# A change to a kernel

A Trainium2 kernel in raw Bass. Each change is traced through the code before it is run; then its result is given, and at the end why.

## The inputs

From the reference program:

~~~python
D_MODEL = 2048
BATCH = 1
SEQ = 1024
DEPTH = 1
DEC_BATCH = 8
DEC_SEQ = 1
PAST_LEN = 1024
PAGE_SIZE = 128
N_META = 16
POOL_WINDOWS = (2, 4, 8, 16)
N_POOL_GROUPS = len(POOL_WINDOWS)
POOL_W = D_MODEL // 2
POOL_GROUP = POOL_W // N_POOL_GROUPS
POOL_PAD = max(POOL_WINDOWS) - 1
ATTN_W = D_MODEL // 2
HEAD_DIM = 128
N_HEADS = ATTN_W // HEAD_DIM
N_KV_HEADS = 2
GQA_GROUP = N_HEADS // N_KV_HEADS
N_IDX_HEADS = 16
IDX_DIM = 64
TOPK_MAX = 256
Q_BLOCK = 128
D_MIX = POOL_W + ATTN_W
SPLIT_WIDTHS = (POOL_W, POOL_W, N_HEADS * HEAD_DIM, N_KV_HEADS * HEAD_DIM, N_KV_HEADS * HEAD_DIM,
                ATTN_W, N_IDX_HEADS * IDX_DIM, IDX_DIM, N_IDX_HEADS)
D_IN_PROJ = sum(SPLIT_WIDTHS)
RMS_EPS = 1e-6
kernel_name = 'hymba_pool_dsa_alibi_step'
_drawn_inputs = setup_inputs
def setup_inputs(seed: int = 0) -> dict:
    key = jax.random.key(seed)
    ks = jax.random.split(key, 14)
    n_pages = PAST_LEN // PAGE_SIZE
    n_used = DEC_BATCH * n_pages
    n_phys = n_used + max(1, n_used // 4)
    nrm = jax.random.normal
    page_table = jax.random.permutation(ks[0], n_phys)[:n_used].reshape(DEC_BATCH, n_pages).astype(jnp.int32)
    return {
        'x_prompt': nrm(ks[1], (BATCH, SEQ, D_MODEL), jnp.float32),
        'x_sample': nrm(ks[2], (DEC_BATCH, DEC_SEQ, D_MODEL), jnp.float32),
        'cache_k': nrm(ks[3], (DEPTH, n_phys, PAGE_SIZE, N_KV_HEADS, HEAD_DIM), jnp.float32),
        'cache_v': nrm(ks[4], (DEPTH, n_phys, PAGE_SIZE, N_KV_HEADS, HEAD_DIM), jnp.float32),
        'cache_idx_k': nrm(ks[5], (DEPTH, n_phys, PAGE_SIZE, IDX_DIM), jnp.float32),
        'state_pool': nrm(ks[6], (DEPTH, DEC_BATCH, POOL_PAD, POOL_W), jnp.float32),
        'page_table': page_table,
        'meta_tokens': nrm(ks[7], (N_META, D_MODEL), jnp.float32),
        'norm_g': 1.0 + 0.1 * nrm(ks[8], (DEPTH, D_MODEL), jnp.float32),
        'w_in': nrm(ks[9], (DEPTH, D_MODEL, D_IN_PROJ), jnp.float32) * D_MODEL ** -0.5,
        'w_pool': nrm(ks[10], (DEPTH, N_POOL_GROUPS, POOL_GROUP, POOL_GROUP), jnp.float32) * POOL_GROUP ** -0.5,
        'pool_scale': 1.0 + 0.1 * nrm(ks[11], (DEPTH, POOL_W), jnp.float32),
        'w_out': nrm(ks[12], (DEPTH, D_MIX, D_MODEL), jnp.float32) * D_MIX ** -0.5,
        'final_norm_g': 1.0 + 0.1 * nrm(ks[13], (D_MODEL,), jnp.float32),
    }
def setup_inputs(seed=0):
    import zlib
    import numpy as np
    out = dict(_drawn_inputs(seed))
    spreads = {}
    factors = {}
    for name, (base, spread) in spreads.items():
        noise = np.random.default_rng([zlib.crc32(name.encode()), seed]).standard_normal(out[name].shape)
        drawn = base * np.exp(spread * noise) if base else spread * noise
        out[name] = jnp.asarray(drawn.astype(out[name].dtype))
    for name, factor in factors.items():
        out[name] = (out[name] * factor).astype(out[name].dtype)
    return out
~~~

## The kernel

This version passes the check below. Parts that the changes do not touch are left out, as marked.

~~~python
from contextlib import ExitStack
import concourse.bass as bass
import numpy as np
from concourse import mybir
F32 = mybir.dt.float32
F32R = mybir.dt.float32r
I32 = mybir.dt.int32
ALU = mybir.AluOpType
ACT = mybir.ActivationFunctionType
AX = mybir.AxisListType
D = 2048
META, SEQ, NSAMP = 16, 1024, 8
L = META + SEQ
T = L + NSAMP
NTILE = -(-T // 128)
TAIL = L - 128 * (NTILE - 1)
POOLW, GROUP, PAD = 1024, 256, 15
HEADS, KVH, HD = 8, 2, 128
IH, ID = 16, 64
PAST, PAGE, NPAGES = 1024, 128, 8
# ... lines 21 to 26 left out
KT = D // 128
HALF = KT // 2
NMAIN = C_QI // 128
NQI = IH * ID // 128
NOUT = D // 128
# ... lines 32 to 36 left out
BANK = 512
# ... lines 38 to 41 left out
NPROB = 3
FIRST_TOPK = TOPK // 128
TOPK_TILES = list(range(FIRST_TOPK, NTILE))
ROUNDS = TOPK // 8
def rows_of(i):
    return 128 if i < NTILE - 1 else TAIL
def cols_of(i):
# ... lines 49 to 58 stand in the diff
    p = np.arange(128)
    c[:, K_ID:K_ID + 128] = np.eye(128)
    c[:, K_S:K_S + L] = np.arange(L)[None]
    for i in range(NTILE):
# ... lines 63 to 69 stand in the diff
    for g in range(4):
        w = 2 << g
# ... lines 72 to 75 left out
def build(nc, io):
    xp, xs_, ck, cv, cik = (io[n] for n in ("x_prompt", "x_sample", "cache_k", "cache_v", "cache_idx_k"))
    state, ptab, meta = io["state_pool"], io["page_table"], io["meta_tokens"]
    norm_g, w_in, w_pool, pscale = io["norm_g"], io["w_in"], io["w_pool"], io["pool_scale"]
    w_out, fin_g, consts = io["w_out"], io["final_norm_g"], io["consts"]
    proj = nc.dram_tensor("proj_scratch", (DIN, T), F32, kind="Internal").ap()
    mixt = nc.dram_tensor("mix_scratch", (D, T), F32, kind="Internal").ap()
# ... lines 83 to 90 left out
    with ExitStack() as top:
        def sem(name):
            return top.enter_context(nc.semaphore(name))
        def sb(name, shape, dt=F32, ctx=top):
            return ctx.enter_context(nc.sbuf_tensor(name, shape, dt))
        ps = top.enter_context(nc.psum_tensor("ps", [128, 8, BANK], F32))
        psf = ps[:, :, :].rearrange("p b c -> p (b c)")
        cst = sb("cst", [128, K_S])
        ident = cst[:, K_ID:K_ID + 128]
        pages = sb("pages", [1, NSAMP * NPAGES], I32)
        with ExitStack() as c1:
            wslot = sb("wslot", [128, 4, NPAGES, KVH * HD], F32, c1)
        wraw = sb("wraw", [128, 4, HALF, 128])
# ... lines 104 to 109 stand in the diff
            pts = sb("pts", [128, 2, BANK], F32, c1)
            with ExitStack() as c2:
                vslot = sb("vslot", [128, 3, NPAGES, KVH * HD], F32, c2)
            qin = sb("qin", [128, 2, HEADS, 128], F32, c1)
# ... lines 114 to 129 stand in the diff
        with ExitStack() as c1:
            late = sb("late", [128, 2 * KT, T], F32, c1)
        ahi = sb("ahi", [128, KT, T], F32R)
        alo = sb("alo", [128, KT, T], F32R)
        with ExitStack() as c1:
# ... lines 135 to 140 left out
        stage = sb("stage", [128, 2, T])
        with ExitStack() as c1:
            with ExitStack() as c2:
                fh6 = sb("fh6", [128, 6, D], F32, c2)
            with ExitStack() as c2:
                orow = sb("orow", [128, 4, T], F32, c2)
# ... lines 147 to 171 left out
        with ExitStack() as c1:
# ... lines 173 to 177 left out
            pt = sb("pt", [128, 2, T], F32, c1)
            with ExitStack() as c2:
                pz = sb("pz", [128, 2, T], F32, c2)
            ulast = sb("ulast", [128, POOLW // 128, PAD + NSAMP], F32, c1)
# ... lines 182 to 187 stand in the diff
            osb = sb("osb", [128, 2, 4, 128], F32, c1)
            knew = sb("knew", [128, KVH, NSAMP], F32, c1)
# ... lines 190 to 202 stand in the diff
        SOFF = {i: sum(keys_of(j) for j in TOPK_TILES if j < i) for i in TOPK_TILES}
        vin = wraw[:, 0:2, :, :].rearrange("p g k n -> p g (k n)")
        relua = wraw[:, 2:4, :, :].rearrange("p g k n -> p (g k n)")
        def score_of(i):
            return score[:, SOFF[i]:SOFF[i] + keys_of(i)]
        S = {}
        for name in ("cst_in", "g_in", "x_in0", "x_in1", "x_in2", "x_sq", "x_rms", "x_sqrt", "x_scaled", "x_scaled_rest",
# ... lines 210 to 213 left out
                     "kvtok_kept0", "kvtok_kept1", "kv_out", "kv_turned", "gated", "o_stored0", "o_stored1",
                     "pv_mm", "vnew_in", "sv_used", "so_copied", "so_turned", "ck_in0", "ck_in1", "cv_in0", "cv_in1", "cv0_in4",
                     "cv0_in5", "cv0_in6", "cv0_in7", "cv1_in4", "cv1_in5", "cv1_in6", "cv1_in7",
                     "sgated", "os_stored", "o_in0", "o_in1", "o_in2", "o_in3", "o_hi", "o_lo",
# ... lines 218 to 225 stand in the diff
                     "wcol_in", "ikn_in", "maxed", "taken", "outs"):
            S[name] = sem(name)
        block = top.enter_context(nc.Block())
        B_MAIN = 1 + NQI
        B_OUT = B_MAIN + NMAIN
        WIDTH0 = ID + IH
        def parity(n):
            return 1 - n % 2
        def uses(n):
            return (n + 1) // 2 if n % 2 else n // 2 + 1
# ... lines 236 to 251 left out
        def load_block(q, n, src, width=128, i=None, guard=True):
            for s in range(2):
                load_half(q, n, s, src, width, 0 if i is None else i, guard)
# ... lines 255 to 263 left out
        def split_lo(dve, n, s, width=128, i=None):
            p = pair(n)
            add = 0 if i is None else 4 * i
# ... lines 267 to 362 left out
        def load_index_keys(q, j, half):
# ... lines 364 to 370 left out
            for b in range(2):
                for k, page in enumerate(page_ids(q, 2 * j + b, first, NPAGES // 2)):
                    q.dma_start((iload0, iload1)[j % 2][:, first + k, b, :], cik[0, bass.ds(page, 1), :, :].rearrange("o s d -> (o s) d")
                                ).then_inc(S[f"ik{half}_in{j % 2}"], 16)
# ... lines 375 to 377 left out
        def final_rows(t):
            if t < 6:
# ... lines 380 to 390 stand in the diff
                q.dma_start(dst[:, first + k, :], src[0, bass.ds(page, 1), :, :, :].rearrange("o s d e -> (o s) (d e)")
# ... lines 392 to 403 stand in the diff
        def quarter(i, r):
            nb = i + 1
            return range(r * nb // 4, (r + 1) * nb // 4)
        def evacuate(act, n, width=128, i=None, func=None, first=False, stored=True, scale=1.0):
# ... lines 408 to 410 left out
            if not first and stored:
                act.wait_ge(S[f"stored{p}"], 16 * (uses(n) - 1) + 16 * add1)
            f = func or ACT.Copy
            b = 3 * pair(n)
            if 1 <= n <= NQI:
                nc.scalar.activation(stage[:, p, RANKED:T].rearrange("p (c t) -> p c t", c=2),
                                     ps[:, b:b + 2, 0:RANKED_CHUNKS[0][1]], f, scale=scale).then_inc(S["evac"], 1)
# ... lines 418 to 424 left out
            nc.scalar.activation(stage[0:width, p, 700:T], ps[0:width, b + 2, 0:T - 700],
                                 f, scale=scale).then_inc(S["evac"], 1)
        def store_block(act, n, dst, width=128, i=None):
# ... lines 428 to 431 left out
            act.dma_start(dst[:, t0:T], stage[0:width, p, t0:T]).then_inc(S[f"stored{p}"], 16)
        ATILES = [8, 7, 6, 5, 4, 3, 2, 1, 0]
        AUNITS = [(i, g) for i in ATILES for g in range(KVH)]
        NHEAD = 4 * len(AUNITS)
        LAG = 7
        def back_blocks(k):
            if k < LAG or k >= NHEAD + LAG:
                return []
            v, r = divmod(k - LAG, 4)
            return [(v, j) for j in quarter(AUNITS[v][0], r)]
        def qbuf(u):
# ... lines 443 to 452 stand in the diff
            return sum(i + 1 for i, _ in AUNITS[:u])
        def dist_of(i):
            if i in SOFF:
                return score_of(i)
            return dist01[:, 128 * (i * (i + 1) // 2):128 * (i * (i + 1) // 2) + keys_of(i)]
        def page_ids(q, b, first=0, count=NPAGES):
            at = b * NPAGES + first
# ... lines 460 to 463 left out
        def _(sp):
            sp.dma_start(cst[:, :], consts[:, 0:K_S]).then_inc(S["cst_in"], 16)
# ... lines 466 to 580 left out
            for n in (B_OUT - 2, B_OUT - 1):
                sp.wait_ge(S[f"stored{parity(n)}"], 16 * uses(n))
# ... lines 583 to 586 left out
            for kv, name in ((0, "k"), (1, "v")):
                cols = slice(kv * KVH * HD, (kv + 1) * KVH * HD)
                sp.dma_start(io[f"new_{name}_prompt"][0, 0, 0:full].rearrange("(t p) g d -> p t (g d)", p=128),
                             kvtok[:, 0:NTILE - 1, cols]).then_inc(S["kv_out"], 16)
                sp.dma_start(io[f"new_{name}_prompt"][0, 0, full:L].rearrange("t g d -> t (g d)"),
                             kvtok[0:TAIL, NTILE - 1, cols]).then_inc(S["kv_out"], 16)
                sp.dma_start(io[f"new_{name}_sample"][0, :, 0].rearrange("b g d -> b (g d)"),
# ... lines 594 to 601 stand in the diff
                r = rows_of(i)
                sp.dma_start(mixt[POOLW + 512 * g:POOLW + 512 * g + 512, 128 * i:128 * i + r]
                             .rearrange("(h p) t -> p h t", p=128),
                             osb[:, u % 2, :, 0:r]).then_inc(S[f"o_stored{u % 2}"], 16)
                if g == 0 and u // KVH + 3 < NTILE:
# ... lines 607 to 628 stand in the diff
            for k in range(4, KT):
                if k == POOLW // 128:
                    with nc.allow_non_contiguous_dma(reason="32-byte rows"):
                        sp.wait_ge(S["sgated"], 1)
                        sp.dma_start(mixt[POOLW:D, L:T].rearrange("(h p) t -> p h t", p=128), osamp[:, :, :]
                                     ).then_inc(S["os_stored"], 16)
                    sp.wait_ge(S["os_stored"], 16)
# ... lines 636 to 642 stand in the diff
            for t in range(3):
                load_early_x(t)
            def load_late_x(u):
                c = slice(128 * (u % NOUT), 128 * (u % NOUT) + 128)
# ... lines 647 to 651 left out
                sp.dma_start(x[0:TAIL, 2, :], xp[0, SEQ - TAIL:SEQ, c]).then_inc(arrived, 16)
                sp.dma_start(x[TAIL:TAIL + NSAMP, 2, :], xs_[:, 0, c]).then_inc(arrived, 16)
# ... lines 654 to 675 left out
        def _(act):
# ... lines 677 to 683 left out
            for i in range(NTILE):
# ... lines 685 to 688 left out
                nc.scalar.activation(xsq[0:n, :], xt[0:n, i % 3, :], ACT.Square,
                                     accum_out=nst[0:n, 0, i:i + 1]).then_inc(S["x_sq"], 1)
# ... lines 691 to 848 left out
            for k in range(NHEAD + LAG):
# ... lines 850 to 861 left out
                if 1 <= k <= NHEAD:
# ... lines 863 to 867 left out
                    nc.scalar.activation(x, x, ACT.Exp, bias=ast[0:n, 0, u % NPROB, r:r + 1], scale=slope(h),
                                         accum_out=ast[0:n, 1, u % NPROB, r:r + 1]).then_inc(S["aexp"], 1)
                if k % 2 and 3 <= k < NHEAD + 2:
                    u, r = divmod(k - 2, 4)
                    n, w = rows_of(AUNITS[u][0]), keys_of(AUNITS[u][0])
# ... lines 873 to 910 stand in the diff
                act.wait_ge(S["w_used"], 2 * n + 2)
                if u < NOUT:
                    to, banks_ = stage[:, p, META:768].rearrange("p (c t) -> p c t", c=2), ps[:, b:b + 2, 0:376]
                else:
                    to, banks_ = stage[:, p, 0:T - 768], ps[:, b, 0:T - 768]
                nc.scalar.activation(to, banks_, ACT.Copy).then_inc(S["evac"], 1)
            square_count = [0]
            def squares(c, q, tiles):
                for t in tiles:
# ... lines 920 to 924 left out
                    nc.scalar.activation(ps[0:n, 2, :], final_rows(t)[0:n, q, :], ACT.Square,
                                         accum_out=fst[0:n, q, t:t + 1]).then_inc(S["squared"], 1)
# ... lines 927 to 969 left out
        def _(dve):
            tick = [0]
            def chain(ins):
                tick[0] += 1
                ins.then_inc(S["small"], 1)
                dve.wait_ge(S["small"], tick[0])
# ... lines 976 to 1149 left out
            def normalize(u, r):
# ... lines 1151 to 1153 left out
                inverse = nc.vector.reciprocal(ast[0:n, 2, u % NPROB, r:r + 1], ast[0:n, 1, u % NPROB, r:r + 1])
# ... lines 1155 to 1159 left out
                nc.vector.tensor_scalar(x, x, ast[0:n, 2, u % NPROB, r:r + 1], None, ALU.mult).then_inc(S["normed0"], 1)
# ... lines 1161 to 1173 left out
            for k in range(NHEAD):
# ... lines 1175 to 1178 left out
                if u >= NPROB and r == 0:
                    dve.wait_ge(S["p_turned"], blocks_to(u - NPROB + 1))
# ... lines 1181 to 1183 left out
                nc.vector.tensor_tensor_reduce(x, dist_of(i)[0:n, :], psf[0:n, o:o + w], 1.0, NEG_TAKEN, ALU.add,
                                               ALU.max, peak).then_inc(S["abias"], 1)
                dve.wait_ge(S["abias"], k + 1)
                nc.vector.tensor_scalar(peak, peak, -slope(4 * g + r), None, ALU.mult).then_inc(S["amax"], 1)
                if k >= 2:
                    normalize(*divmod(k - 2, 4))
                if g == KVH - 1 and r == 2 and u // KVH + 1 < NTILE:
# ... lines 1191 to 1237 stand in the diff
                dve.wait_ge(S["h_turned"], u + 1)
                if c == 0:
# ... lines 1240 to 1246 left out
                a, at = n // 4, slice(128 * (n % 4), 128 * (n % 4) + 128)
# ... lines 1248 to 1272 left out
            def scale(t, first, last):
# ... lines 1274 to 1306 left out
        def _(pe):
# ... lines 1308 to 1482 left out
            def scores(k):
# ... lines 1484 to 1491 left out
                pieces = banks(w) if o % BANK == 0 else [(BANK * b + w % BANK, BANK) for b in range(w // BANK)]
# ... lines 1493 to 1515 left out
            for k in range(NHEAD + LAG):
# ... lines 1517 to 1521 left out
                for v, j in back_blocks(k):
# ... lines 1523 to 1525 left out
                    if j == 0:
                        pe.wait_ge(S["normed0"], 2 * v + 2)
                        pe.wait_ge(S["normed1"], 2 * v + 2)
# ... lines 1529 to 1533 left out
                    last.then_inc(S["p_turned"], 1)
# ... lines 1535 to 1537 left out
                    t += 1
            if waiting:
# ... lines 1540 to 1604 stand in the diff
                if u == 0:
                    pe.wait_ge(S["sgated"], 1)
# ... lines 1607 to 1615 left out
            for u in range(UNITS):
                n = B_OUT + u
                pe.wait_ge(S["evac"], before(n) + 1)
                for s in range(2):
# ... lines 1620 to 1635 stand in the diff
        def _(pool):
            tick = [0]
            def chain(ins):
                tick[0] += 1
                ins.then_inc(S["pool_step"], 1)
                pool.wait_ge(S["pool_step"], tick[0])
            for i in range(NTILE):
# ... lines 1643 to 1649 left out
                nc.gpsimd.tensor_tensor(x, x, gb[0:n, DSPLIT:D], ALU.mult).then_inc(S["x_scaled_rest"], 1)
# ... lines 1651 to 1673 left out
            for g in range(POOLW // GROUP):
# ... lines 1675 to 1693 left out
                nc.gpsimd.tensor_tensor(pz[:, :, :], pz[:, :, :], pt[:, :, :], ALU.mult).then_inc(S["p_gated"], 1)
# ... lines 1695 to 1697 left out
            for t in range(FIRST_TOPK):
                pool.wait_ge(S["dist_made"], FIRST_TOPK)
                nc.gpsimd.affine_select(out=dist_of(t), in_=dist_of(t), compare_op=ALU.is_ge, fill=NEG_BIAS,
                                        base=128 * t, pattern=[[-1, keys_of(t)]], channel_multiplier=1
                                        ).then_inc(S["dist_masked"], 1)
            pool.wait_ge(S["kv_turned"], NTILE)
            pool.wait_ge(S["pages_in"], 16)
# ... lines 1705 to 1711 stand in the diff
                pool.wait_ge(S["squared"], 24 + 3 * (q + 1))
                for t in LATE_TILES:
                    n = cols_of(t)
                    x = final_rows(t)[0:n, q, :]
                    nc.gpsimd.tensor_tensor(x, x, fg[0:n, q, :], ALU.mult).then_inc(S["hg_made"], 1)
# ... lines 1717 to 1723 left out
def kernel(**inputs):
# ... lines 1725 to 1729 left out
    io = {n: nc.dram_tensor(n, a.shape, mybir.dt.from_np(a.dtype), kind="ExternalInput").ap()
          for n, a in arrays.items()}
    for n, shape in _OUTS:
        io[n] = nc.dram_tensor(n, shape, F32, kind="ExternalOutput").ap()
# ... lines 1734 to 1736 left out
~~~

## The check

Each version is built for the chip and then run in the instruction-level simulator with its race detector on. The run must end, and the outputs must be finite and agree with the reference within bounds. A version can fail by a data race, a semaphore race, a deadlock, NaN or inf, wrong values, a read of memory that it has not written, or a refusal by the build. The simulator fills memory that was never written with NaN and refuses most reads of bytes that still belong to an earlier tile.

## Change 1, to the kernel above

~~~diff
--- before.py
+++ after.py
@@ -49,10 +49,12 @@
     return 128 if i < NTILE - 1 else T - 128 * i
 def keys_of(i):
     return min(128 * (i + 1), L)
+def sample_row(b):
+    return 32 * (b % 4) + 8 * (b // 4)
 def banks(width):
     return [(c, min(BANK, width - c)) for c in range(0, width, BANK)]
 K_ID, K_TQ, K_ESEL, K_ONEB, K_SLOPE, K_TOKEN, K_CINV, K_STATE, K_S = np.cumsum(
-    [0, 128, NTILE, 64, 8, 1, TAIL, 4 * 16, 4 * 8]).tolist()
+    [0, 128, NTILE, 128, 8, 1, TAIL, 4 * 16, 4 * 8]).tolist()
 K_ALL = K_S + L
 def constants():
     c = np.zeros((128, K_ALL), np.float32)
@@ -63,7 +65,7 @@
         c[:, K_TQ + i] = -(128 * i + p)
     c[32:40, K_TQ + NTILE - 1] = -PAST
     for b in range(NSAMP):
-        c[32 + b, K_ESEL + 8 * b:K_ESEL + 8 * b + 8] = 1
+        c[32 + b, K_ESEL + sample_row(b):K_ESEL + sample_row(b) + 8] = 1
         c[16 * b:16 * b + 16, K_ONEB + b] = 1
     c[:, K_SLOPE] = 2.0 ** -(p % 8 + 1)
     c[p, K_TOKEN + p % TAIL] = 1
@@ -104,6 +106,8 @@
         whi = sb("whi", [128, 2, HALF, 128], F32R)
         wlo = sb("wlo", [128, 2, HALF, 128], F32R)
         with ExitStack() as c1:
+            with ExitStack() as c2:
+                skt1 = sb("skt1", [128, 4, PAST], F32, c2)
             akh = sb("akh", [128, KVH, L], F32R, c1)
             akl = sb("akl", [128, KVH, L], F32R, c1)
             kvtok = sb("kvtok", [128, NTILE, 2 * KVH * HD], F32, c1)
@@ -114,16 +118,15 @@
             qh = sb("qh", [128, 2, HEADS, 128], F32R, c1)
             ql = sb("ql", [128, 2, HEADS, 128], F32R, c1)
             slot = sb("slot", [128, 2, NPAGES, KVH * HD], F32, c1)
+            vnew0 = sb("vnew0", [1, NSAMP // 2 * KVH * HD], F32, c1)
             with ExitStack() as c2:
                 prob = sb("prob", [128, NPROB, 4, L], F32, c2)
             with ExitStack() as c2:
-                slot67 = sb("slot67", [128, 2, NPAGES, KVH * HD], F32, c2)
+                vslot67 = sb("vslot67", [128, 2, NPAGES, KVH * HD], F32, c2)
                 vslot3 = sb("vslot3", [128, NPAGES, KVH * HD], F32, c2)
-                skt = sb("skt", [128, 2, PAST], F32, c2)
-                qz = sb("qz", [128, NSAMP * KVH, 64], F32, c2)
-                sbias = sb("sbias", [64, PAST + 1], F32, c2)
-                sprob = sb("sprob", [64, PAST + 1], F32, c2)
-                spt = sb("spt", [128, NPAGES + 1, 64], F32, c2)
+                skt0 = sb("skt0", [128, 4, PAST], F32, c2)
+                sprob = sb("sprob", [128, PAST + 1], F32, c2)
+                spt = sb("spt", [128, NPAGES + 1, 128], F32, c2)
         with ExitStack() as c1:
             oparts = sb("oparts", [128, KT, 2, T], F32R, c1)
             ohi, olo = oparts[:, :, 0, :], oparts[:, :, 1, :]
@@ -182,6 +185,8 @@
             ulrow = sb("ulrow", [PAD + NSAMP, POOLW], F32, c1)
             strow = sb("strow", [NSAMP * PAD, POOLW], F32, c1)
         with ExitStack() as c1:
+            with ExitStack() as c2:
+                vnew1 = sb("vnew1", [1, NSAMP // 2 * KVH * HD], F32, c2)
             spos = sb("spos", [128, L], F32, c1)
             dist01 = sb("dist01", [128, 3 * 128], F32, c1)
             zin = sb("zin", [128, 2, HEADS, 128], F32, c1)
@@ -190,13 +195,11 @@
             qsamp = sb("qsamp", [128, HEADS, NSAMP], F32, c1)
             zsamp = sb("zsamp", [128, HEADS, NSAMP], F32, c1)
             ast = sb("ast", [128, 3, NPROB, 4], F32, c1)
-            sst64 = sb("sst64", [64, 3], F32, c1)
+            sfold = sb("sfold", [128, 3], F32, c1)
             osamp = sb("osamp", [128, HEADS, NSAMP], F32, c1)
             vtail = sb("vtail", [128, KVH, T - 128 * (NTILE - 1)], F32, c1)
-            with ExitStack() as c2:
-                kin = sb("kin", [128, KVH, T], F32, c2)
-            with ExitStack() as c2:
-                vnew = sb("vnew", [1, NSAMP * KVH * HD], F32, c2)
+            kin = sb("kin", [128, KVH, T], F32, c1)
+            qz = sb("qz", [128, NSAMP * KVH, 32], F32, c1)
         dead = late[:, :, 0:BANK]
         fg = dead[:, 12:16, :]
         xblk = dead[:, 16:18, 0:384].rearrange("p b (t d) -> p b t d", d=128)
@@ -218,8 +221,8 @@
                      "xb_in0", "xb_in1", "h_added", "h_turned", "squared", "fx_in",
                      "fg_in", "hg_made", "f_scale", "f_act", "f_rms", "f_sqrt", "f_done", "y_out0", "y_out1",
                      "ak_hi", "ak_lo", "knew_kept", "aqk", "aq_hi", "aq_lo", "p_turned", "pt_copied", "amax", "aexp",
-                     "abias", "normed0", "normed1", "inverse", "dist_made", "dist_masked", "sk_turned", "sk_copied", "sqk", "smax", "sexp",
-                     "sp_turned", "spt_copied", "qz_made", "sdist", "sbias_made", "snormed",
+                     "abias", "normed0", "normed1", "inverse", "dist_made", "dist_masked", "sk_turned", "sk_copied0", "sk_copied1", "sqk", "smax", "sexp",
+                     "sp_turned", "spt_copied0", "spt_copied1", "qz_made", "sinverse",
                      "kiw_turned", "kiw_kept", "kiraw_in", "ki_hi", "ki_lo", "q_in", "q_hi", "q_lo",
                      "logits", "relu_done", "scored", "score_init", "wlast_in", "last_summed", "last_scored",
                      "ik0_in0", "ik0_in1", "ik1_in0", "ik1_in1", "ik_turned", "ik_copied", "qb_ready", "slogits", "srelu", "ssum", "ssum_kept",
@@ -380,11 +383,22 @@
                 return fh6[:, t, :].rearrange("p (s c) -> p s c", c=BANK)
             return dead[:, 4 * (t - 6):4 * (t - 6) + 4, :]
         def key_slot(b):
-            return wslot[:, b, :, :] if b < 4 else late_slot(b)
-        def late_slot(b):
-            return slot[:, b - 4, :, :] if b < 6 else slot67[:, b - 6, :, :]
+            if b < 4:
+                return wslot[:, b, :, :]
+            if b < 6:
+                return slot[:, b - 4, :, :]
+            home = (stage, kin)[b - 6][:, :, :].rearrange("p a t -> p (a t)")
+            return home[:, 0:NPAGES * KVH * HD].rearrange("p (k c) -> p k c", k=NPAGES)
         def value_slot(b):
-            return vslot[:, b, :, :] if b < 3 else vslot3[:, :, :] if b == 3 else late_slot(b)
+            if b < 4:
+                return vslot[:, b, :, :] if b < 3 else vslot3[:, :, :]
+            return slot[:, b - 4, :, :] if b < 6 else vslot67[:, b - 6, :, :]
+        def sample_turn(m):
+            r, j = divmod(m, 4)
+            half, g = divmod(r, KVH)
+            return j + 4 * half, g
+        def turned_keys(m):
+            return (skt0, skt1)[m // 4 % 2][:, m % 4, :]
         def load_pages(q, src, dst, b, half, arrived):
             first = half * NPAGES // 2
             for k, page in enumerate(page_ids(q, b, first, NPAGES // 2)):
@@ -392,12 +406,15 @@
                             ).then_inc(S[arrived], 16)
         def load_keys(q, b, half):
             if b == 6:
-                q.wait_ge(S["p_turned"], blocks_to(len(AUNITS)))
-                q.wait_ge(S[f"ck_in{half}"], 8 * 6 * NPAGES)
+                for n in (B_OUT - 2, B_OUT - 1):
+                    q.wait_ge(S[f"stored{parity(n)}"], 16 * uses(n))
+            if b == 7:
+                q.wait_ge(S["ak_lo"], 1)
+                q.wait_ge(S["knew_kept"], 1)
             load_pages(q, ck, key_slot(b), b, half, f"ck_in{half}")
         def load_values(q, b, half):
-            if b >= 4:
-                q.wait_ge(S["sk_turned"], KVH * (b + 1))
+            if b in (4, 5):
+                q.wait_ge(S["sk_turned"], 4 * 3 + b - 4 + 1)
             load_pages(q, cv, value_slot(b), b, half, f"cv_in{half}" if b < 4 else f"cv{half}_in{b}")
         def slope(h):
             return 2.0 ** -(h + 1)
@@ -443,10 +460,11 @@
             return (u // KVH) % 2
         def score_bank(k, w):
             return 0 if k % 2 == 0 else 1536 - (w - 2 * BANK if w > 2 * BANK else 0)
-        SAMPLE_BANKS = (0, 1, 2, 5)
-        sout = skt[0:HEADS, :, :].rearrange("p a (j c) -> p (a j) c", c=BANK)
+        sout = skt0[:, 0:2, 0:KVH * HD]
+        OPERAND_ORDER = [2, 3, 0, 1] + list(range(4, KT))
         def sample_out(b):
-            return ps[0:HEADS, SAMPLE_BANKS[b // 2], 256 * (b % 2):256 * (b % 2) + 256]
+            at = 32 * (b % 4)
+            return ps[at:at + 32, b // 4, 0:KVH * HD]
         def out_bank(u):
             return 7 if u % 2 == 0 else 2
         def blocks_to(u):
@@ -594,8 +612,10 @@
                              kvtok[TAIL:TAIL + NSAMP, NTILE - 1, cols]).then_inc(S["kv_out"], 16)
             sp.wait_ge(S["ak_lo"], 1)
             sp.wait_ge(S["knew_kept"], 1)
-            sp.dma_start(vnew[0:1, :].rearrange("o (b c) -> o b c", b=NSAMP),
-                         kvtok[TAIL:TAIL + NSAMP, NTILE - 1, KVH * HD:2 * KVH * HD]).then_inc(S["vnew_in"], 16)
+            for half, new in enumerate((vnew0, vnew1)):
+                r = TAIL + NSAMP // 2 * half
+                sp.dma_start(new[0:1, :].rearrange("o (b c) -> o b c", b=NSAMP // 2),
+                             kvtok[r:r + NSAMP // 2, NTILE - 1, KVH * HD:2 * KVH * HD]).then_inc(S["vnew_in"], 16)
             load_q(2)
             for u, (i, g) in enumerate(AUNITS):
                 sp.wait_ge(S["gated"], u + 1)
@@ -607,22 +627,22 @@
                     load_q(u // KVH + 3)
                 if g == KVH - 1 and u // KVH + 2 < NTILE:
                     load_z(u // KVH + 2)
-                if 2 <= u < 8:
+                if 2 <= u < 2 + NSAMP:
                     load_keys(sp, u - 2, 0)
                 if u == len(AUNITS) - 2:
                     sp.wait_ge(S["p_turned"], blocks_to(len(AUNITS)))
-                    for b in (6, 7):
-                        load_keys(sp, b, 0)
-                    for b in range(4):
+                    for b in (0, 1, 2, 3, 6, 7):
                         load_values(sp, b, 0)
-            for k in range(4):
-                sp.dma_start(orow[:, k, :], mixt[128 * k:128 * k + 128, :]).then_inc(S[f"o_in{k}"], 16)
+            def load_operand(n):
+                k = OPERAND_ORDER[n]
+                sp.dma_start(orow[:, n % 4, :], mixt[128 * k:128 * k + 128, :]).then_inc(S[f"o_in{n % 4}"], 16)
+            for n in range(4):
+                load_operand(n)
+            sp.wait_ge(S["sk_turned"], 8)
+            load_block(sp, B_OUT, w_out[0, :, 0:128])
             load_values(sp, 4, 0)
             load_values(sp, 5, 0)
-            load_block(sp, B_OUT, w_out[0, :, 0:128])
             load_block(sp, B_OUT + 1, w_out[0, :, 128:256])
-            load_values(sp, 6, 0)
-            load_values(sp, 7, 0)
             def load_early_x(t):
                 for r0, n, src in x_parts(t):
                     sp.dma_start(fh6[r0:r0 + n, t, :], src).then_inc(S["fx_in"], 16)
@@ -636,7 +656,7 @@
                     for p in range(2):
                         sp.wait_ge(S[f"o_stored{p}"], 16 * len(AUNITS[p::2]))
                 sp.wait_ge(S["o_lo"], k - 3)
-                sp.dma_start(orow[:, k % 4, :], mixt[128 * k:128 * k + 128, :]).then_inc(S[f"o_in{k % 4}"], 16)
+                load_operand(k)
                 if k in (11, 13, 15):
                     load_early_x(3 + (k - 11) // 2)
             sp.wait_ge(S["o_lo"], KT)
@@ -873,38 +893,41 @@
                     act.wait_ge(S["inverse"], (k - 1) // 2)
                     x = prob[0:n, u % NPROB, r, 0:w]
                     nc.scalar.activation(x, x, ACT.Copy, scale=ast[0:n, 2, u % NPROB, r:r + 1]).then_inc(S["normed1"], 1)
-            def operand_hi(k):
-                act.wait_ge(S[f"o_in{k % 4}"], 16 * (k // 4 + 1))
-                nc.scalar.activation(ohi[:, k, :], orow[:, k % 4, :], ACT.Copy).then_inc(S["o_hi"], 1)
-            for m in range(NSAMP * KVH):
-                b, g = divmod(m, KVH)
+            def operand_hi(n):
+                act.wait_ge(S[f"o_in{n % 4}"], 16 * (n // 4 + 1))
+                nc.scalar.activation(ohi[:, OPERAND_ORDER[n], :], orow[:, n % 4, :], ACT.Copy).then_inc(S["o_hi"], 1)
+            for m in range(0, NSAMP * KVH, 2):
                 act.wait_ge(S["sk_turned"], m + 1)
-                if m == 0:
-                    act.wait_ge(S["p_turned"], blocks_to(len(AUNITS)))
-                if m >= 2:
-                    act.wait_ge(S["sqk"], m - 1)
-                nc.scalar.activation(skt[:, m % 2, :], psf[:, 2048 + 1024 * (m % 2):3072 + 1024 * (m % 2)],
-                                     ACT.Copy).then_inc(S["sk_copied"], 1)
-                if m == 8:
+                if m >= 8:
+                    act.wait_ge(S["sqk"], m // 4 - 1)
+                nc.scalar.activation(turned_keys(m), psf[:, 2048:3072], ACT.Copy).then_inc(S["sk_copied0"], 1)
+                if m == 10:
                     act.wait_ge(S["kv_out"], 16 * 6)
-                    act.wait_ge(S["vnew_in"], 16)
-                if m in (8, 10, 12, 14):
-                    operand_hi((m - 8) // 2)
+                    act.wait_ge(S["vnew_in"], 16 * 2)
+                if m in (10, 12):
+                    operand_hi((m - 10) // 2)
             act.wait_ge(S["smax"], 1)
-            nc.scalar.activation(sprob[:, :], sprob[:, :], ACT.Exp, bias=sst64[:, 0:1],
-                                 scale=cst[0:64, K_SLOPE:K_SLOPE + 1],
-                                 accum_out=sst64[:, 1:2]).then_inc(S["sexp"], 1)
+            nc.scalar.activation(sprob[:, :], psf[:, 0:PAST + 1], ACT.Exp, bias=sfold[:, 0:1],
+                                 scale=cst[:, K_SLOPE:K_SLOPE + 1],
+                                 accum_out=sfold[:, 1:2]).then_inc(S["sexp"], 1)
             for s in range(2):
                 split_hi(act, B_OUT, s)
             act.wait_ge(S["sp_turned"], 1)
-            nc.scalar.activation(spt[:, 0:NPAGES, :], ps[:, 3, :].rearrange("p (j r) -> p j r", r=64), ACT.Copy)
-            nc.scalar.activation(spt[0:1, NPAGES, :], ps[0:1, 4, 0:64], ACT.Copy).then_inc(S["spt_copied"], 1)
-            for j in range(NSAMP // 2):
-                act.wait_ge(S["sv_used"], 2 * j + 2)
-                nc.scalar.activation(sout[:, j, :], ps[0:HEADS, SAMPLE_BANKS[j], :], ACT.Copy).then_inc(S["so_copied"], 1)
-            act.wait_ge(S["so_turned"], NSAMP // 2)
-            for k in range(4, KT):
-                operand_hi(k)
+            nc.scalar.activation(spt[:, 0:4, :], ps[:, 3, :].rearrange("p (j r) -> p j r", r=128), ACT.Copy)
+            nc.scalar.activation(spt[0:1, NPAGES, :], ps[0:1, 5, 0:128], ACT.Copy).then_inc(S["spt_copied0"], 1)
+            for n in (2, 3):
+                operand_hi(n)
+            act.wait_ge(S["sinverse"], 1)
+            for half in range(2):
+                act.wait_ge(S["sv_used"], half + 1)
+                nc.scalar.activation(sout[:, half, :], ps[:, half, 0:KVH * HD], ACT.Copy, scale=sfold[:, 2:3]
+                                     ).then_inc(S["so_copied"], 1)
+                if half == 0:
+                    for n in (4, 5, 6):
+                        operand_hi(n)
+            act.wait_ge(S["so_turned"], 1)
+            for n in range(7, KT):
+                operand_hi(n)
             def out_evacuate(u):
                 n = B_OUT + u
                 p, b = parity(n), 3 * pair(n)
@@ -1191,47 +1214,58 @@
                     query_rest(u // KVH + 1)
                 if r == 0 and u >= 3:
                     gate(u - 3)
+                if k == 32:
+                    chain(nc.vector.memset(qz[:, :, :], 0.0))
+                    for m in range(NSAMP * KVH):
+                        b, kv = sample_turn(m)
+                        at = 8 * (b // 4) + 4 * kv
+                        x = nc.vector.tensor_copy(qz[:, m, at:at + 4], qsamp[:, 4 * kv:4 * kv + 4, b])
+                    x.then_inc(S["qz_made"], 1)
             normalize(len(AUNITS) - 1, 2)
             normalize(len(AUNITS) - 1, 3)
             gate(len(AUNITS) - 3)
             gate(len(AUNITS) - 2)
-            dve.wait_ge(S["p_turned"], blocks_to(len(AUNITS)))
-            chain(nc.vector.memset(qz[:, :, :], 0.0))
-            for m in range(NSAMP * KVH):
-                b, g = divmod(m, KVH)
-                x = nc.vector.tensor_copy(qz[:, m, 8 * b + 4 * g:8 * b + 4 * g + 4], qsamp[:, 4 * g:4 * g + 4, b])
-            x.then_inc(S["qz_made"], 1)
             gate(len(AUNITS) - 1)
-            dve.wait_ge(S["sdist"], 1)
-            nc.vector.tensor_copy(sbias[:, :], psf[0:64, 0:PAST + 1]).then_inc(S["sbias_made"], 1)
-            def operand_lo(k):
-                dve.wait_ge(S["o_hi"], k + 1)
-                nc.vector.tensor_tensor(olo[:, k, :], orow[:, k % 4, :], ohi[:, k, :].bitcast(F32),
+            def operand_lo(n):
+                k = OPERAND_ORDER[n]
+                dve.wait_ge(S["o_hi"], n + 1)
+                nc.vector.tensor_tensor(olo[:, k, :], orow[:, n % 4, :], ohi[:, k, :].bitcast(F32),
                                         ALU.subtract).then_inc(S["o_lo"], 1)
-            for k in range(4):
-                operand_lo(k)
-            dve.wait_ge(S["sqk"], NSAMP * KVH)
-            dve.wait_ge(S["sbias_made"], 1)
-            chain(nc.vector.tensor_tensor(sprob[:, :], psf[0:64, 0:PAST + 1], sbias[:, :], ALU.add))
-            chain(nc.vector.tensor_reduce(sst64[:, 0:1], sprob[:, :], AX.X, ALU.max))
-            nc.vector.scalar_tensor_tensor(out=sst64[:, 0:1], in0=sst64[:, 0:1], scalar=-1.0,
-                                           in1=cst[0:64, K_SLOPE:K_SLOPE + 1], op0=ALU.mult, op1=ALU.mult
+            for m in range(1, NSAMP * KVH, 2):
+                dve.wait_ge(S["sk_turned"], m + 1)
+                if m >= 8:
+                    dve.wait_ge(S["sqk"], m // 4 - 1)
+                nc.vector.tensor_copy(turned_keys(m), psf[:, 3072:4096]).then_inc(S["sk_copied1"], 1)
+                if m == 13:
+                    operand_lo(0)
+            operand_lo(1)
+            dve.wait_ge(S["sqk"], 4)
+            chain(nc.vector.tensor_reduce(sfold[:, 0:1], psf[:, 0:PAST + 1], AX.X, ALU.max))
+            nc.vector.scalar_tensor_tensor(out=sfold[:, 0:1], in0=sfold[:, 0:1], scalar=-1.0,
+                                           in1=cst[:, K_SLOPE:K_SLOPE + 1], op0=ALU.mult, op1=ALU.mult
                                            ).then_inc(S["smax"], 1)
             dve.wait_ge(S["sexp"], 1)
-            chain(nc.vector.reciprocal(sst64[:, 2:3], sst64[:, 1:2]))
-            nc.vector.tensor_scalar(sprob[:, :], sprob[:, :], sst64[:, 2:3], None, ALU.mult).then_inc(S["snormed"], 1)
+            nc.vector.reciprocal(sfold[:, 2:3], sfold[:, 1:2]).then_inc(S["sinverse"], 1)
+            dve.wait_ge(S["sp_turned"], 1)
+            nc.vector.tensor_copy(spt[:, 4:NPAGES, :], ps[:, 4, :].rearrange("p (j r) -> p j r", r=128)
+                                  ).then_inc(S["spt_copied1"], 1)
             for s in range(2):
                 split_lo(dve, B_OUT, s)
-            dve.wait_ge(S["so_turned"], NSAMP // 2)
-            for g in range(KVH):
-                heads = slice(4 * g, 4 * g + 4)
-                turned = ps[:, 6, 0:KVH * HEADS * NSAMP].rearrange("p (b x) -> p b x", b=NSAMP)
-                last = nc.vector.tensor_tensor(osamp[:, heads, :].rearrange("p h b -> p b h"),
-                                               turned[:, :, HEADS * g + 4 * g:HEADS * g + 4 * g + 4],
-                                               zsamp[:, heads, :].rearrange("p h b -> p b h"), ALU.mult)
+            for n in range(2, 7):
+                operand_lo(n)
+            dve.wait_ge(S["so_turned"], 1)
+            for half in range(2):
+                for g in range(KVH):
+                    heads, mates = slice(4 * g, 4 * g + 4), slice(4 * half, 4 * half + 4)
+                    at = 128 * (KVH * half + g)
+                    turned = ps[:, 6, at:at + 128].rearrange("p (j x) -> p j x", x=32)
+                    x0 = 8 * half + 4 * g
+                    last = nc.vector.tensor_tensor(osamp[:, heads, mates].rearrange("p h b -> p b h"),
+                                                   turned[:, :, x0:x0 + 4],
+                                                   zsamp[:, heads, mates].rearrange("p h b -> p b h"), ALU.mult)
             last.then_inc(S["sgated"], 1)
-            for k in range(4, KT):
-                operand_lo(k)
+            for n in range(7, KT):
+                operand_lo(n)
             chain(nc.vector.memset(fst[:, :, :], 0.0))
             def add_residual(u):
                 c, n = divmod(u, NOUT)
@@ -1540,65 +1574,74 @@
                 weighted(*waiting)
             pe.wait_ge(S["abias"], NHEAD)
             pe.wait_ge(S["pt_copied"], blocks_to(len(AUNITS)))
-            for m in range(NSAMP * KVH + 1):
-                if m < NSAMP * KVH:
-                    b, g = divmod(m, KVH)
-                    if g == 0 and b in (0, 6):
-                        for half in range(2):
-                            pe.wait_ge(S[f"ck_in{half}"], 8 * NPAGES * (6 if b == 0 else NSAMP))
-                    if m == 1:
-                        pe.wait_ge(S["gated"], len(AUNITS))
-                        for c, w in banks(PAST + 1):
-                            last = nc.tensor.matmul(psf[0:64, c:c + w], cst[32:40, K_ESEL:K_ESEL + 64],
-                                                    score_of(NTILE - 1)[32:40, c:c + w], start=True, stop=True)
-                        last.then_inc(S["sdist"], 1)
-                    if m >= 2:
-                        pe.wait_ge(S["sk_copied"], m - 1)
-                    for k in range(NPAGES):
-                        o = 2048 + 1024 * (m % 2) + 128 * k
-                        last = nc.tensor.transpose(psf[:, o:o + 128], key_slot(b)[:, k, 128 * g:128 * g + 128], ident)
-                    last.then_inc(S["sk_turned"], 1)
-                if m == 1:
-                    pe.wait_ge(S["qz_made"], 1)
-                    pe.wait_ge(S["sbias_made"], 1)
-                    pe.wait_ge(S["knew_kept"], 1)
-                if m:
-                    b, g = divmod(m - 1, KVH)
-                    pe.wait_ge(S["sk_copied"], m)
-                    q = qz[:, m - 1, :]
-                    for c, w in banks(PAST):
-                        nc.tensor.matmul(psf[0:64, c:c + w], q, skt[:, (m - 1) % 2, c:c + w], start=m == 1,
-                                         stop=m == NSAMP * KVH)
-                    nc.tensor.matmul(psf[0:64, PAST:PAST + 1], q, knew[:, g, b:b + 1], start=m == 1,
-                                     stop=m == NSAMP * KVH).then_inc(S["sqk"], 1)
-            pe.wait_ge(S["snormed"], 1)
+            def turn_keys(m):
+                b, g = sample_turn(m)
+                if m == 0:
+                    for half in range(2):
+                        pe.wait_ge(S[f"ck_in{half}"], 8 * NPAGES * NSAMP)
+                if m >= 2:
+                    pe.wait_ge(S[f"sk_copied{m % 2}"], m // 2)
+                for k in range(NPAGES):
+                    o = 2048 + 1024 * (m % 2) + 128 * k
+                    last = nc.tensor.transpose(psf[:, o:o + 128], key_slot(b)[:, k, 128 * g:128 * g + 128], ident)
+                last.then_inc(S["sk_turned"], 1)
+            def sample_scores(r):
+                pe.wait_ge(S["sk_copied0"], 2 * r + 2)
+                pe.wait_ge(S["sk_copied1"], 2 * r + 2)
+                pieces = [(j, c, BANK) for c in range(0, PAST, BANK) for j in range(4)] + [(j, PAST, 1) for j in range(4)]
+                for j, c, w in pieces:
+                    b, g = sample_turn(4 * r + j)
+                    keys = turned_keys(4 * r + j)[:, c:c + w] if c < PAST else knew[:, g, b:b + 1]
+                    last = nc.tensor.matmul(psf[32 * j:32 * j + 32, c:c + w], qz[:, 4 * r + j, :], keys,
+                                            start=False, stop=r == 3)
+                last.then_inc(S["sqk"], 1)
+            turn_keys(0)
+            turn_keys(1)
+            pe.wait_ge(S["gated"], len(AUNITS))
+            for c, w in banks(PAST + 1):
+                nc.tensor.matmul(psf[:, c:c + w], cst[32:40, K_ESEL:K_ESEL + 128],
+                                 score_of(NTILE - 1)[32:40, c:c + w], start=True, stop=False)
+            turn_keys(2)
+            turn_keys(3)
+            pe.wait_ge(S["qz_made"], 1)
+            pe.wait_ge(S["knew_kept"], 1)
+            for r in range(4):
+                if r < 3:
+                    turn_keys(4 * r + 4)
+                    turn_keys(4 * r + 5)
+                sample_scores(r)
+                if r < 3:
+                    turn_keys(4 * r + 6)
+                    turn_keys(4 * r + 7)
+            pe.wait_ge(S["sexp"], 1)
             for k in range(NPAGES):
-                nc.tensor.transpose(ps[:, 3, 64 * k:64 * k + 64], sprob[:, 128 * k:128 * k + 128], ident[0:64, 0:64])
-            nc.tensor.transpose(ps[0:1, 4, 0:64], sprob[:, PAST:PAST + 1], ident[0:64, 0:64]).then_inc(S["sp_turned"], 1)
-            pe.wait_ge(S["spt_copied"], 1)
-            pe.wait_ge(S["vnew_in"], 16)
-            def turn_samples(j):
-                pe.wait_ge(S["so_copied"], j + 1)
-                for x in range(2 * KVH):
-                    o = HEADS * (2 * KVH * j + x)
-                    last = nc.tensor.transpose(ps[:, 6, o:o + HEADS], sout[:, j, 128 * x:128 * x + 128],
-                                               ident[0:HEADS, 0:HEADS])
-                last.then_inc(S["so_turned"], 1)
-            for b in range(NSAMP):
-                for half in range(2):
-                    if b == 0:
-                        pe.wait_ge(S[f"cv_in{half}"], 16 * 4 * NPAGES // 2)
-                    if b >= 4:
-                        pe.wait_ge(S[f"cv{half}_in{b}"], 16 * NPAGES // 2)
-                o = HEADS * b
+                nc.tensor.transpose(psf[:, 1536 + 128 * k:1536 + 128 * k + 128], sprob[:, 128 * k:128 * k + 128], ident)
+            nc.tensor.transpose(ps[0:1, 5, 0:128], sprob[:, PAST:PAST + 1], ident).then_inc(S["sp_turned"], 1)
+            pe.wait_ge(S["spt_copied0"], 1)
+            pe.wait_ge(S["spt_copied1"], 1)
+            pe.wait_ge(S["vnew_in"], 32)
+            for half in range(2):
+                for part in range(2):
+                    if half == 0:
+                        pe.wait_ge(S[f"cv_in{part}"], 16 * 4 * NPAGES // 2)
+                        continue
+                    for b in range(4, NSAMP):
+                        pe.wait_ge(S[f"cv{part}_in{b}"], 16 * NPAGES // 2)
                 for k in range(NPAGES):
-                    nc.tensor.matmul(sample_out(b), spt[:, k, o:o + HEADS],
-                                     value_slot(b)[:, k, :], start=k == 0, stop=False)
-                nc.tensor.matmul(sample_out(b), spt[0:1, NPAGES, o:o + HEADS], vnew[0:1, 256 * b:256 * b + 256],
-                                 start=False, stop=True).then_inc(S["sv_used"], 1)
-                if b >= 2 and b % 2 == 0:
-                    turn_samples(b // 2 - 1)
-            turn_samples(NSAMP // 2 - 1)
+                    for j in range(4):
+                        b = j + 4 * half
+                        nc.tensor.matmul(sample_out(b), spt[:, k, 32 * j:32 * j + 32], value_slot(b)[:, k, :],
+                                         start=k == 0, stop=False)
+                for j in range(4):
+                    last = nc.tensor.matmul(sample_out(j + 4 * half), spt[0:1, NPAGES, 32 * j:32 * j + 32],
+                                            (vnew0, vnew1)[half][0:1, 256 * j:256 * j + 256], start=False, stop=True)
+                last.then_inc(S["sv_used"], 1)
+            pe.wait_ge(S["so_copied"], 2)
+            for half in range(2):
+                for g in range(KVH):
+                    at = 128 * (KVH * half + g)
+                    last = nc.tensor.transpose(ps[:, 6, at:at + 128], sout[:, half, 128 * g:128 * g + 128], ident)
+            last.then_inc(S["so_turned"], 1)
             def turn_h(u):
                 n = B_OUT + u
                 pe.wait_ge(S["evac"], n + 1)
@@ -1620,16 +1663,16 @@
                     pe.wait_ge(S["w_lo"], 2 * n + s + 1)
                     if s and u:
                         turn_h(u - 1)
-                    for k in range(HALF):
-                        a = s * HALF + k
+                    for n0, a in enumerate(OPERAND_ORDER[s * HALF:(s + 1) * HALF]):
+                        k = a % HALF
                         if u == 0:
-                            pe.wait_ge(S["o_lo"], a + 1)
+                            pe.wait_ge(S["o_lo"], s * HALF + n0 + 1)
                         for w, x in ((whi, 0), (whi, 1), (wlo, 0)):
                             for c, (t0, tn) in enumerate(OUT_CHUNKS[u // NOUT]):
                                 last = nc.tensor.matmul(ps[:, 3 * pair(n) + c, 0:tn], w[:, s, k, :],
                                                         oparts[:, a, x, t0:t0 + tn],
-                                                        start=a == 0 and w is whi and x == 0,
-                                                        stop=a == KT - 1 and w is wlo)
+                                                        start=a == OPERAND_ORDER[0] and w is whi and x == 0,
+                                                        stop=a == OPERAND_ORDER[-1] and w is wlo)
                     last.then_inc(S["w_used"], 1)
             turn_h(UNITS - 1)
         @block.gpsimd
@@ -1705,7 +1748,7 @@
             for b in range(NSAMP):
                 load_keys(pool, b, 1)
             pool.wait_ge(S["p_turned"], blocks_to(len(AUNITS)))
-            for b in range(NSAMP):
+            for b in (0, 1, 2, 3, 6, 7, 4, 5):
                 load_values(pool, b, 1)
             pool.wait_ge(S["fg_in"], 16)
             for q in range(3):
~~~

### Trace

1. Hunks in order.
- Constants: `sample_row(b)`; K_ESEL grows from 64 to 128 columns and is re-addressed.
- SBUF: `skt1`, `vnew0`, `vnew1`, `skt0`, `vslot67` and `sfold` are new; `sprob` and `spt` go to 128 rows/columns; `qz` is now 32 wide and lives beside `kin`.
- Semaphores: `sk_copied0/1`, `spt_copied0/1` and `sinverse` are new; `sdist`, `sbias_made` and `snormed` go.
- Slots: keys 6 and 7 go into `stage` and `kin`; `sample_turn` gives a new order; `load_keys` and `load_values` have new waits.
- `sample_out` now uses 32-partition quadrants of banks 0 and 1; OPERAND_ORDER is introduced.
- SP: two `vnew` loads, keys for eight samples, a new value order, and a wait on `sk_turned` 8.
- ACT: even key copies, exp straight from PSUM, scaled output copies.
- DVE: `qz` at k == 32, odd key copies, a reduce from PSUM, half of `spt`.
- PE: `turn_keys`/`sample_scores`, value matmuls, output transposes, operand order. Pool: value order.

2. Bias and query layout. Sample b takes rows 32*(b%4)+8*(b//4) and the next 7: b=0 gives 0..7, b=4 gives 8..15, b=7 gives 104..111. `qz` puts the four heads at `8 * (b // 4) + 4 * kv`, so b=7, kv=1 is columns 12..15 of quadrant 3. Row mod 8 is the head, which matches K_SLOPE. Rows 16..31 of each quadrant get bias 0 and score 0, so their exp is 1 and their sum 1025, both finite. The layout is consistent.

3. Score accumulation. Does `start=False` add to the bias? The bias matmuls write psf[0:128] in banks 0, 1 and one column of bank 2 with `start=True`. The Trainium skill's PSUM page says such a write sets the bits for its columns, and later matmuls without the flag add there. For r = 0..3 each j writes its own quadrant in the same columns, so the bits hold and no other group starts in those banks meanwhile.

4. Key double buffer. `sk_copied{m%2}` is awaited at m//2: m=2 needs 1 ACT copy, m=15 needs 7 DVE copies. `turned_keys` is skt0 for m 0..3 and 8..11, skt1 for 4..7 and 12..15. The copy of m=8 waits for sqk 1, that of m=12 for sqk 2. PE issues turns 4 and 5, scores 0, turns 6 and 7, so score 0 never needs a later copy. No cycle.

5. Which waits guard the first PSUM writes of the new PE section? The removed loop ran the keys of m=0, then at m == 1 executed `pe.wait_ge(S["gated"], len(AUNITS))` before the transposes of m=1. The new code reads `turn_keys(0)`, `turn_keys(1)`, and only then `pe.wait_ge(S["gated"], len(AUNITS))`.

`turn_keys(1)` has o = 2048 + 1024 + 128*k, that is 3072..4095: bank 6 for k 0..3 and bank 7 for k 4..7. `out_bank(u)` is 7 for even u, so unit 16, the last even one of 18, has its output in bank 7, and unit 17 in bank 2. `turn_keys(0)` touches only banks 4 and 5.

6. Does anything else order `gate(16)` before that write? Gates run on DVE: in the loop `gate(u - 3)` at r == 0, so gate(14) at u=17. After the loop come `normalize(17, 2)`, `normalize(17, 3)`, then gate(15), gate(16), gate(17).
- `abias` = 72 is raised by the last loop trip, before gate(15).
- `normed0` >= 36 for unit 17 is met by the normalizations, still before gate(15).
- `pt_copied` counts copies of turned probabilities. DVE's printed tail after its loop has no such copy, and no printed wait orders the copies after gate(16).
- `turn_keys(0)` waits only `ck_in` = 8*8*8 = 512. SP issues key 7 at u=9, after `gated` 10 only; the other waits of `load_keys` concern stored projections, `ak_lo` and `knew_kept`. Pool issues its half before any final gate.
- `turn_keys(1)` has m < 2 and waits on nothing.

The bodies of `weighted` and `gate` are left out. Reuse of unit 17's bank 2 needs unit 15 gated, a count of 16; unit 16's gate needs 17. No printed wait supplies it. Thus transposes into bank 7 and DVE's read of unit 16's output there stand unordered. Same bank, same partitions, two engines: the Trainium skill's PSUM page says such a pair raises a collision, and the write may also replace data not yet gated.

7. Could timing always save it? PE still does unit 17's last weighted block and eight transposes of m=0 before bank 7 is touched, and DVE needs two gates. That is a likely margin but not an order; the check has a race detector.

8. Remaining SBUF overlays. From akh's base: akh and akl take 16640 bytes, skt1 16384, so skt1 stays inside them; their readers ended with abias 72. One operand is 2*1048*4 = 8384 bytes, so operands 2 and 3 span 16768..33536, beyond skt1 and over kvtok, which ACT releases by `kv_out` and `vnew_in` 32 at m == 10. Operands 0 and 1 follow sexp, after skt1's last read. Operands 4..6 reach 58688, within vslot, and follow `sv_used` 1; operand 7 reaches slot and follows `so_turned`. These close.

9. Loads. wslot is overwritten after `sk_turned` 8; samples 0..3 are m 0..7. slot for value 4 waits 13, value 5 waits 14: their last key turns are m=12 and m=13. stage and kin hold 2096 floats against 2048 used. These close too.

10. Tail PSUM. Probabilities turn into banks 3, 4 and 5 after `sexp`; ACT copies bank 3, DVE bank 4, ACT one row of bank 5. Value groups start once per quadrant of banks 0 and 1, and quadrants clear independently. Output copies use 1/sum by row, and gate columns 8*half + 4*g agree with step 2. Matmul outputs start at 0, 32, 64 or 96.

11. Weighing. No arithmetic, space or deadlock fault emerged. The one fault is met early in the sample section: the `gated` wait now stands after the write of bank 7. It is unordered on every schedule as far as printed lines show; only an unseen stronger wait, such as one in `weighted`, would close it. The forecast is a data race in PSUM bank 7 between PE's `turn_keys(1)` and DVE's `gate(16)`.

Verdict before the run: it fails with a data race (chance of passing: 18 in 100).

### Result

The version failed with a data race.

~~~text
PsumBankConflict: PSUM bank conflict (core 0): PE WRITE(ps) and the earlier DVE READ(ps) both use PSUM bank 7, partitions 0-31, and nothing orders them: the earlier instruction is DVE instruction #1169 and engine PE is only synchronized with DVE instructions through #1168.
Prior Instruction I-5447 : DVE TensorTensor wait:S[o_stored0]>=128 out=[dt.float32@osb_set:[[1024, 128], [1, 512]]] in=[dt.float32@ps_set+3584:[[4096, 128], [1, 512]], dt.float32@zin_set:[[2048, 128], [1, 512]]] op=AluOpType.mult  update:S[gated]++1
Current Instruction I-11992 :  PE Matmult out=[dt.float32@ps_set+3584:[[4096, 128], [1, 128]]] in=[dt.float32@cst_set:[[386, 128], [1, 128]], dt.float32@wslot_set+3072:[[8192, 128], [1, 128]]] start_tensor_calc=True stop_tensor_calc=True is_transpose=True tile_size=(128, 128) tile_position=(0, 0) 
~~~

## Trying a fix

Steps 5 and 6 found it: I-11992 is a `turn_keys(1)` transpose into bank 7. DVE #1169 reads unit 16's output there, while PE is synchronized only through #1168. The repair moves the `gated` wait before `turn_keys(1)`; `turn_keys(0)` uses banks 4 and 5 and stays ahead.

~~~diff
--- before.py
+++ after.py
@@ -1597,6 +1597,6 @@
                 last.then_inc(S["sqk"], 1)
             turn_keys(0)
+            pe.wait_ge(S["gated"], len(AUNITS))
             turn_keys(1)
-            pe.wait_ge(S["gated"], len(AUNITS))
             for c, w in banks(PAST + 1):
                 nc.tensor.matmul(psf[:, c:c + w], cst[32:40, K_ESEL:K_ESEL + 128],
~~~

`gated` 18 covers both unit 16 in bank 7 and unit 17 in bank 2, ahead of every write there. DVE runs its gates before the odd key copies, so no cycle arises, and no count or space changes. The remaining risk is a fault hidden behind this one, chiefly `vnew1` over `spos`, whose readers are left out, or another overlay. The printed counts otherwise close, so passing is likely. Chance of passing: 80 in 100.

The patched version passed the check.

The pass confirms that the order on bank 7 was the fault the check met, and shows no second one; the patched version was not run on a chip. The patch cures it with slightly more order than needed: bank 7 needs 17 gates, and the wait for 18 also keeps the transposes of m = 1 from overlapping `gate(17)`. The change otherwise stays whole. No other printed place needs the same mend. The risk named for `vnew1` over `spos` rested on left-out lines.

## Why change 1 failed

The Trainium skill's PSUM page decides the case: two engines on one bank and quadrant need an order between them, whichever bytes they touch. On a chip, overlap raises a collision and spoils data; without overlap an early write would still destroy ungated output. Before the change the `gated` wait ran at `m == 1`, ahead of the transposes of m = 1, and that protected bank 7.

The trace in hindsight. The forecast was right, and by the real cause. Step 5 decided it by comparing the place of the `gated` wait with the banks of `turn_keys(1)`; step 6 named `gate(16)`, and the message confirms both the bank and the pair.

The deciding recounts hold in steps 5 and 6: 3072 to 4095 covers banks 6 and 7, `ck_in` reaches 512 in each half, `gate(14)` is the last inside the loop, and `normed0` reaches 36 before `gate(15)`.

Step 6's open doubt was a stronger wait inside the left-out `weighted`; the message's "nothing orders them" settles it. Its remark on reusing bank 2 and step 7's timing margin rested on left-out lines. The trace named no second fault, and the patched version passed with only the wait moved.

To carry over. When a loop with a wait at one iteration is split into separate calls, compute which PSUM banks each call writes and check that the wait still precedes the first call that reuses a bank which another engine may still be reading or writing.
